# A change to a kernel

A Trainium2 kernel in Tile for eight cores. Each change is traced through the code before it is run; then its result is given, and at the end why.

## The inputs

From the reference program:

~~~python
D_MODEL = 1024
BATCH = 1
SEQ = 512
DEPTH = 1
N_HEADS = 8
HEAD_DIM = 64
ATTN_WIDTH = N_HEADS * HEAD_DIM
IDX_HEADS = 4
IDX_DIM = 64
TOPK_MAX = 256
Q_BLOCK = 128
POOL_WINDOWS = (2, 4, 8, 16)
POOL_GROUPS = 4
POOL_GROUP_DIM = 128
POOL_WIDTH = POOL_GROUPS * POOL_GROUP_DIM
D_FF = 2816
CONV_WIDTH = 3
EPS = 1e-6
N_MOD = 6
IN_SIZES = (ATTN_WIDTH, ATTN_WIDTH, ATTN_WIDTH,
            IDX_HEADS * IDX_DIM, IDX_DIM, IDX_HEADS,
            POOL_WIDTH,
            D_MODEL, D_MODEL)
IN_TOTAL = sum(IN_SIZES)
kernel_name = "hybrid_dsa_pool_convffn_block"
_drawn_inputs = setup_float32
def setup_float32(seed: int = 0) -> dict:
    key = jax.random.key(0)
    ks = jax.random.split(key, 20)
    f = jnp.float32
    D = D_MODEL
    nrm = lambda k, shape, fan: jax.random.normal(k, shape, f) * (fan ** -0.5)
    return {
        "x": jax.random.normal(ks[0], (BATCH, SEQ, D), f),
        "c": jax.random.normal(ks[1], (BATCH, D), f),
        "w_ada": nrm(ks[2], (DEPTH, D, N_MOD * D), D) * 0.5,
        "b_ada": jax.random.normal(ks[3], (DEPTH, N_MOD * D), f) * 0.02,
        "norm1_g": 1.0 + 0.05 * jax.random.normal(ks[4], (DEPTH, D), f),
        "w_in": nrm(ks[5], (DEPTH, D, IN_TOTAL), D),
        "q_norm_g": 1.0 + 0.05 * jax.random.normal(ks[6], (DEPTH, HEAD_DIM), f),
        "k_norm_g": 1.0 + 0.05 * jax.random.normal(ks[7], (DEPTH, HEAD_DIM), f),
        "w_attn_br": nrm(ks[8], (DEPTH, ATTN_WIDTH, D), ATTN_WIDTH),
        "w_pool_grp": nrm(ks[9], (DEPTH, POOL_GROUPS, POOL_GROUP_DIM, POOL_GROUP_DIM), POOL_GROUP_DIM),
        "pool_scale": 1.0 + 0.1 * jax.random.normal(ks[10], (DEPTH, POOL_WIDTH), f),
        "w_pool_br": nrm(ks[11], (DEPTH, POOL_WIDTH, D), POOL_WIDTH),
        "w_out": nrm(ks[12], (DEPTH, D, D), D),
        "norm2_g": 1.0 + 0.05 * jax.random.normal(ks[13], (DEPTH, D), f),
        "w_up": nrm(ks[14], (DEPTH, D, 2 * D_FF), D),
        "conv_w": nrm(ks[15], (DEPTH, CONV_WIDTH, 2 * D_FF), CONV_WIDTH),
        "conv_b": jax.random.normal(ks[16], (DEPTH, 2 * D_FF), f) * 0.02,
        "w_down": nrm(ks[17], (DEPTH, D_FF, D), D_FF),
    }
def setup_float32(seed=0):
    import zlib
    import numpy as np
    out = dict(_drawn_inputs(seed))
    spreads = {}
    factors = {'norm1_g': 3.005,
     'q_norm_g': 8.0,
     'k_norm_g': 8.0,
     'pool_scale': 3.569,
     'norm2_g': 3.736,
     'conv_b': 8.0}
    for name, (base, spread) in spreads.items():
        noise = np.random.default_rng([zlib.crc32(name.encode()), seed]).standard_normal(out[name].shape)
        drawn = base * np.exp(spread * noise) if base else spread * noise
        out[name] = __import__('jax').numpy.asarray(drawn.astype(out[name].dtype))
    for name, factor in factors.items():
        out[name] = (out[name] * factor).astype(out[name].dtype)
    return out
def setup_inputs():
    return {k: jnp.asarray(v).astype(jnp.bfloat16) for k, v in setup_float32(0).items()}
~~~

## The kernel

This version passes the check below. Parts that the changes do not touch are left out, as marked.

~~~python
import ml_dtypes
import numpy as np
import concourse.bass as bass
import concourse.tile as tile
from concourse import mybir
from concourse.libnrt import CoreAddress, get_dma_mask_from_physical, logical_to_physical_core_id
BF = mybir.dt.bfloat16
F32 = mybir.dt.float32
I16 = mybir.dt.int16
I32 = mybir.dt.int32
A = mybir.AluOpType
AF = mybir.ActivationFunctionType
X = mybir.AxisListType.X
ALL = ("core_a", "core_b", "hbm")
NEG = -1e30
MASKED = -1e37
TAKEN = -(2.0**126)
HUGE = 3e38
STEPS = (336.0, 48.0, 7.0, 1.0)
SPAN = 2352.0
KEY_UNIT = 2.0**111
EPS = 1e-6
def input_shard_spec():
    return {
        "x": (None, ALL, None),
        "c": (None, ALL),
        "w_ada": (None, ALL, None),
        "w_attn_br": (None, None, ALL),
        "w_pool_br": (None, None, ALL),
    }
def _constants():
# ... lines 32 to 38 left out
    search = np.concatenate([np.tile(eye2, (1, 2)), -1024 * eye2, TAKEN * eye2, later], 1)
# ... lines 40 to 77 left out
    return (
        base.astype(bf), band.astype(bf), causal.astype(bf), aug.astype(bf),
        np.tile(eye2, (1, 2)).astype(np.float32), search.astype(bf), sel,
    )
def _route_to_first(arm, sender=None):
    first = arm.logical - arm.logical % 8
    source = arm.logical if sender is None else first + sender
    src, dst = (logical_to_physical_core_id(c, arm.node_id_4) for c in (source, first))
    to = CoreAddress.from_physical(dst)
    return to.pnc, to.rid, get_dma_mask_from_physical(src, dst)
def kernel(tc: tile.TileContext, ins: dict, outs: list) -> None:
    nc = tc.nc
    V, S, T, P = nc.vector, nc.scalar, nc.tensor, nc.gpsimd
# ... lines 91 to 94 left out
    with tc.sbuf_pool(name="sb", bufs=1) as sb, tc.psum_pool(name="ps", bufs=1) as pp, tc.manual_schedule():
        def sbt(shape, dt, name, tag=None):
            return sb.tile(shape, dt, name=name, tag=tag or name)
        def bank(i, name, shape=(128, 512), dt=F32):
            return pp.tile(list(shape), dt, name=name, tag=f"bank{i}")
        def load(dst, src):
            nc.sync.dma_start(out=dst, in_=src)
# ... lines 102 to 113 left out
        S.dma_start(out=xo[:], in_=ins["x"][0])
# ... lines 115 to 118 left out
        def rows(name):
            return ins[name].rearrange("o (k p) -> (o k) p", p=128)
        S.dma_start(out=veca[0:8, :], in_=rows("norm1_g"))
        S.dma_start(out=veca[8:56, :], in_=rows("b_ada"))
# ... lines 123 to 147 left out
        def gate(dst):
            P.memset(dst, 0.0)
        def load_heads():
            for i, off in enumerate((0, 512, 1024, 1860)):
                load(wq[:, :, 64 * i : 64 * i + 64], w_in[:, :, bass.ds(pid * 64 + off, 64)])
            load(causal[:], causal_d[bass.ds(pid, 1), :, :].rearrange("o p f -> (o p) f"))
# ... lines 154 to 162 left out
        def load_branches():
# ... lines 164 to 167 left out
            for j in range(3):
                load(cvv[2 + 2 * j : 4 + 2 * j, :], cwd[j, :, bass.ds(pid * 352, 352)])
            for i, off in enumerate((2372, 3396)):
                load(wg[:, :, 128 * i : 128 * i + 128], w_in[:, :, bass.ds(pid * 128 + off, 128)])
            load(wgrp[:], ins["w_pool_grp"][0].rearrange("g c d -> c g d"))
# ... lines 173 to 181 left out
        def load_down(j, parts):
            n = 128 if j < 2 else 96
            for c in parts:
                load(wd[j][0:n, 2 * c : 2 * c + 2, :], w_down[128 * j : 128 * j + n, 2 * c : 2 * c + 2, :])
        mg1 = sbt([128, 8, 16], F32, "mg1")
        mg2 = sbt([128, 8, 32], F32, "mg2")
        hT = sbt([128, 8, 8, 64], BF, "hT")
        kiT = sbt([128, 8, 2, 64], BF, "kiT")
# ... lines 190 to 192 left out
        mT = sbt([128, 8, 64], BF, "mT")
        h2T = [sbt([128, 8, 64 * n], BF, f"h2T{i}") for i, n in enumerate((2, 2, 4))]
        actA = [sbt([128, 8, 64], BF, f"actA{j}") for j in range(3)]
        ends = (slice(0, 256), slice(256, 512))
        fall = [sbt([128, 8, cs.stop - cs.start], BF, f"fall{c}") for c, cs in enumerate(ends)]
        shared = [mg1, mg2, hT, kiT, pooled, mk, oall, mT, *h2T, *actA, *fall]
        G = [list(range(8))]
        with tc.collective(replica_groups=G, shared_outs=[t[:] for t in shared], sems=19) as cc:
            sems = list(cc.sems)
            warm_count = [0]
            def warm(b, n):
                warm_count[0] += 1
                t = bank(b, f"warm{warm_count[0]}")
                for _ in range(n):
                    T.matmul(t[:], lhsT=zero[:, 0:128], rhs=zero[:], start=True, stop=True)
            def send(dst, src, pattern="R p f -> S p R f"):
                s = sems.pop(0)
                return dst, s, cc.remote_dma_broadcast_einops(dst, src, remote_sem=s, repeat=pattern)
            def send_all(dst, src):
                s = sems.pop(0)
                return dst, s, cc.remote_dma_broadcast_einops(dst, src, remote_sem=s, rearrange="R p S f -> S p R f")
            def recv(handle):
                dst, s, inc = handle
                cc.wait_inc(s, inc, acquire=[dst])
            warm(7, 8)
            sc32 = sbt([128, 1], F32, "sc32")
            S.activation(sc32[:], ct[:], AF.Silu)
# ... lines 220 to 222 left out
            def mod_partials(ps, first, n):
                for t in range(n):
                    for h in range(2):
                        T.matmul(
                            ps[:, t : t + 1], lhsT=wa[:, 128 * (first + t) : 128 * (first + t) + 128],
                            rhs=scp[:, h : h + 1], start=h == 0, stop=h == 1,
                        )
# ... lines 230 to 234 left out
            mp1 = sbt([128, 16], F32, "mp1")
            V.tensor_reduce(out=mp1[:], in_=psm[:].rearrange("p (t h) -> p t h", h=2), op=A.add, axis=X)
            x_mg1 = send(mg1[:], mp1[:])
            gate(widx[0:1, 4, 0:1])
            load(widx[:, 4:8, :], w_in[:, 4:8, 1536:1860])
# ... lines 240 to 250 left out
            P.tensor_tensor(out=rstd[:], in0=ms[:], in1=mhalf[0:64, 0:1], op=A.pow)
            recv(x_mg1)
            i2w = sbt([128, 4, 128], BF, "i2w")
            for i, step in enumerate(STEPS):
                P.tensor_scalar(out=i2w[:, i, :], in0=i2f[:], scalar1=step, scalar2=0.0, op0=A.mult, op1=A.add)
            dg = sbt([64, 2, 64], BF, "dg")
# ... lines 257 to 261 left out
            T.transpose(psv[:], veca[:], ident[0:56, 0:56])
            vt = sbt([128, 56], F32, "vt")
            S.copy(vt[:], psv[:])
            sizes = (5, 3)
            def block(tiles, k):
                i = int(k >= sizes[0])
                o = 64 * (k - i * sizes[0])
                return tiles[i][:, o : o + 64]
            psx = [bank(b, f"psx{i}", (128, 64 * n)) for i, (b, n) in enumerate(zip((1, 5), sizes))]
            for k in range(8):
                for h in range(2):
                    T.matmul(
                        block(psx, k), lhsT=xo[:, 128 * k : 128 * k + 128], rhs=dg[:, h, :], start=h == 0, stop=h == 1
                    )
            warm(7, 5)
            mod1 = sbt([128, 16], F32, "mod1")
            V.tensor_reduce(out=mod1[:], in_=mg1[:].rearrange("p r t -> p t r"), op=A.add, axis=X)
            V.tensor_tensor(out=mod1[:], in0=mod1[:], in1=vt[:, 8:24], op=A.add)
            a1 = sbt([128, 8], F32, "a1")
            V.scalar_tensor_tensor(
                out=a1[:], in0=mod1[:, 8:16], scalar=1.0, in1=vt[:, 0:8], op0=A.add, op1=A.mult
            )
            h32, hhi, hlo = [
                [sbt([128, 64 * n], dt, f"{name}{i}") for i, n in enumerate(sizes)]
                for name, dt in (("h32", F32), ("hhi", BF), ("hlo", BF))
            ]
            def spread(column, n):
                return column.rearrange("p (k o) -> p k o", o=1).to_broadcast([128, n, 64])
# ... lines 290 to 296 left out
            for k in range(5, 8):
                S.activation(
                    block(h32, k), block(psx, k), AF.Identity, scale=a1[:, k : k + 1], bias=mod1[:, k : k + 1]
                )
            S.copy(hhi[1][:], h32[1][:])
            V.tensor_tensor(out=hlo[1][:], in0=h32[1][:], in1=hhi[1][:], op=A.subtract)
            parts = [(src, k) for src in (hhi, hlo) for k in range(8)]
            def rows_of(src, k):
                return block(src, k)
            psk = bank(2, "psk", (128, 64))
            psi = [bank(b, f"psi{m}", (128, 64)) for m, b in enumerate((0, 4))]
            psw = bank(3, "psw", (128, 4))
            def index_keys(which):
                for n in which:
                    src, k = parts[n]
                    for g in range(2):
                        T.matmul(
                            psk[64 * g : 64 * g + 64, :], lhsT=widx[:, k, 256:320], rhs=rows_of(src, k),
                            start=n == 0, stop=n == 15,
                        )
            def index_queries(m, which):
                for n in which:
                    src, k = parts[n]
                    T.matmul(
                        psi[m][:], lhsT=widx[:, k, 128 * m : 128 * m + 128], rhs=rows_of(src, k),
                        start=n == 0, stop=n == 15,
                    )
# ... lines 324 to 336 left out
            kp = sbt([128, 2, 64], BF, "kp")
            S.copy(kp[:, 0, :], psk[:])
            V.tensor_tensor(out=kp[:, 1, :], in0=psk[:], in1=kp[:, 0, :], op=A.subtract)
            x_ki = send(kiT[:].rearrange("p r h t -> p r (h t)"), kp[:].rearrange("p h t -> p (h t)"))
            x_h = [
                send(hT[:, 5 * i : 5 * i + n, :, :], hhi[i][:].rearrange("p (k t) -> p k t", k=n), "R p k t -> S p k R t")
                for i, n in enumerate(sizes)
            ]
            warm(7, 5)
            for g in range(2):
                rs = slice(64 * g, 64 * g + 64)
                for m in range(2):
                    S.copy(qb[rs, 0, m, rs], psi[m][rs, :])
                    V.tensor_tensor(out=qb[rs, 1, m, rs], in0=psi[m][rs, :], in1=qb[rs, 0, m, rs], op=A.subtract)
            S.activation(tiny[:], tiny[:], AF.Exp)
# ... lines 352 to 359 left out
            V.scalar_tensor_tensor(out=awp[:], in0=wp[:], scalar=-1.0, in1=wp[:], op0=A.mult, op1=A.max)
            recv(x_ki)
            for x in x_h:
                recv(x)
            gate(vecb[0:1, 0:1])
            load_branches()
            psl = [bank((5, 1)[j], f"psl{j}") for j in range(2)]
            for j in range(2):
                for n, (qh, kh) in enumerate(((0, 0), (1, 0), (0, 1))):
                    T.matmul(psl[j][:], lhsT=qb[:, qh, j, :], rhs=kiT[:, :, kh, :], start=n == 0, stop=n == 2)
            r0 = sbt([128, 512], F32, "r0", tag="s0")
# ... lines 371 to 377 left out
            def project(i, half):
                if i % 2 == 0 and half == 0:
                    psq[i // 2] = bank((0, 1)[i // 2], f"psq{i // 2}")
                p, o = psq[i // 2], 256 * (i % 2)
                for k in range(4 * half, 4 * half + 4):
                    T.matmul(
                        p[:, o : o + 256], lhsT=hT[:, k, 2 * i : 2 * i + 2, :].rearrange("p r t -> p (r t)"),
                        rhs=wq[:, k, :], start=k == 0, stop=k == 7,
                    )
            def squares(i):
                p, o = psq[i // 2], 256 * (i % 2)
                for j in range(2):
                    S.activation(
                        junk[:, 0:64], p[:, o + 64 * j : o + 64 * j + 64], AF.Square, accum_out=ssq[:, i, j : j + 1]
                    )
            def values(j):
                S.copy(
                    vu[:, 2 * j : 2 * j + 2, :], psq[j][:].rearrange("p (i c) -> p i c", i=2)[:, :, 128:256]
                )
            rq = sbt([128, 8], F32, "rq")
            rq2 = sbt([128, 8], F32, "rq2")
            def root(j):
                c = slice(4 * j, 4 * j + 4)
                P.tensor_scalar(
                    out=rq[:, c], in0=ssq[:, 2 * j : 2 * j + 2, :].rearrange("p i j -> p (i j)"), scalar1=1.0 / 64,
                    scalar2=EPS, op0=A.mult, op1=A.add,
                )
                P.tensor_tensor(out=rq2[:, c], in0=rq[:, c], in1=mhalf[:, c], op=A.pow)
            plo = sbt([64, 512], BF, "plo")
            x_pool = []
            def pool():
                psp = bank(4, "psp", (64, 512))
                for i in range(4):
# ... lines 411 to 414 left out
                    if i:
# ... lines 416 to 418 left out
                        )
                S.copy(plo[:], psp[:])
                x_pool.append(send(pooled[:], plo[:]))
            gq32 = sbt([64, 2], F32, "gq32")
            S.activation(gq32[:, 0:1], gqk[:, 0:1], AF.Copy, scale=0.125)
            S.copy(gq32[:, 1:2], gqk[:, 1:2])
            pst = []
            def scale(i):
                for j in range(2):
                    o = 256 * (i % 2) + 64 * j
                    S.activation(
                        qk[:, i, 64 * j : 64 * j + 64], psq[i // 2][:, o : o + 64], AF.Copy,
                        scale=rq2[:, 2 * i + j : 2 * i + j + 1],
                    )
            def turn(i):
                if not pst:
                    pst.append(bank(3, "pst", (64, 2, 512), BF))
                for j in range(2):
                    T.transpose(pst[0][:, j, 128 * i : 128 * i + 128], qk[:, i, 64 * j : 64 * j + 64], ident)
            def heads(j):
                S.activation((qT, kT)[j][0:64, :], pst[0][:, j, :], AF.Copy, scale=gq32[:, j : j + 1])
            vtb = sbt([128, 36], F32, "vtb")
            vt2, vt3 = vtb[:, 0:12], vtb[:, 12:36].rearrange("p (j r) -> p j r", j=3)
            def vectors():
                psv2 = bank(4, "psv2", (128, 36), BF)
                T.transpose(psv2[:, 0:12], vecb[:], ident[0:12, 0:12])
                for j in range(3):
                    n = 128 if j < 2 else 96
                    T.transpose(psv2[0:n, 12 + 8 * j : 20 + 8 * j], cvv[:, 128 * j : 128 * j + n], ident[0:8, 0:8])
                S.copy(vtb[:, 0:28], psv2[:, 0:28])
                S.copy(vtb[0:96, 28:36], psv2[0:96, 28:36])
            tg = sbt([128, 2, 512], F32, "tg")
            psg = {}
            def gates(j, first, last):
                if first == 0:
                    psg[j] = bank((7, 4)[j], f"psg{j}")
                for k in range(first, last):
                    T.matmul(
                        psg[j][:], lhsT=wg[:, k, 128 * j : 128 * j + 128], rhs=hT[:, k, :, :],
                        start=k == 0, stop=k == 7,
                    )
            def squash(j):
                S.activation(tg[:, j, :], psg[j][:], AF.Tanh, scale=0.5)
            wgT = sbt([128, 4, 128], BF, "wgT")
            wps = sbt([128, 4, 128], BF, "wps")
            def groups():
                psgt = bank(5, "psgt", (128, 4, 128), BF)
                for g in range(4):
                    T.transpose(psgt[:, g, :], wgrp[:, g, :], ident)
                S.copy(wgT[:], psgt[:])
            def scaled_branch():
                for g in range(4):
                    P.tensor_scalar(
                        out=wps[:, g, :], in0=wpb[:, g, :], scalar1=vt2[:, 8 + g : 9 + g], scalar2=0.0,
                        op0=A.mult, op1=A.add,
                    )
            pses = []
            weff = sbt([64, 8, 128], BF, "weff")
            def pool_weights(b):
                pse = bank((6, 5)[b], f"pse{b}", (64, 4, 128))
                for r in range(4):
                    g, h = (4 * b + r) // 2, r % 2
                    T.matmul(
                        pse[:, r, :], lhsT=wgT[:, g, 64 * h : 64 * h + 64], rhs=wps[:, g, :], start=True, stop=True
                    )
                pses.append(pse)
            def copy_weights():
                for b in range(2):
                    V.tensor_copy(weff[:, 4 * b : 4 * b + 4, :], pses[b][:])
            mp2 = sbt([128, 32], F32, "mp2")
            def rest_of_mod(q):
                mod_partials(pn[:, 8 + 8 * q : 16 + 8 * q], 16 + 8 * q, 8)
            pss = [bank(b, f"pss{c}", (128, 256)) for c, b in enumerate((6, 3))]
            halves = (slice(0, 256), slice(256, 512))
            for c, cs in enumerate(halves):
                T.matmul(pss[c][:], lhsT=i2b[0:64, :], rhs=causal[:, cs], start=True, stop=False)
                for j, r in enumerate((r0, r1)):
                    T.matmul(pss[c][:], lhsT=dwp[:, j, :], rhs=r[:, cs], start=False, stop=j == 1)
            most = sbt([128, 2], F32, "most")
            for j, r in enumerate((r0, r1)):
                V.tensor_reduce(out=most[:, j : j + 1], in_=r[:], op=A.max, axis=X)
            am = sbt([128, 2], BF, "am")
            V.tensor_tensor(out=am[:], in0=most[:], in1=awp[:], op=A.mult)
# ... lines 502 to 510 left out
            flip = sbt([128, 512], I16, "flip", tag="mg")
            key = sbt([128, 512], I16, "key", tag="h2")
            bound = sbt([128, 1], BF, "bound")
            kb = sbt([128, 1], F32, "kb")
# ... lines 515 to 517 left out
            def signs(c):
                S.activation(
                    ja[:, halves[c]], pss[c][:], AF.Sign, bias=csl[:, 32 * c : 32 * c + 1], scale=1.0 - 2 * c,
                    accum_out=sg[:, c : c + 1],
                )
            def flips(c):
                V.tensor_scalar(
                    out=flip[:, halves[c]], in0=sbf[:, halves[c]].bitcast(I16), scalar1=0.0, scalar2=32767.0,
                    op0=A.is_lt, op1=A.mult,
                )
            def keys(c):
                V.tensor_tensor(
                    out=key[:, halves[c]], in0=flip[:, halves[c]], in1=sbf[:, halves[c]].bitcast(I16),
                    op=A.bitwise_xor,
                )
            S.copy(sbf[:, halves[0]], pss[0][:])
            for c in range(2):
                signs(c)
# ... lines 536 to 562 left out
            def zeros1():
                V.tensor_scalar(out=z[:], in0=key[0:64, :], scalar1=0.0, scalar2=None, op0=A.is_equal)
                psz.append(bank(4, "psz", (128, 4, 64), BF))
                for j in range(4):
                    T.transpose(psz[0][:, j, :], z[:, 128 * j : 128 * j + 128], ident[0:64, 0:64])
            def zeros2():
                psr.append(bank(5, "psr", (64, 512)))
                for j in range(4):
                    T.matmul(
                        psr[0][:, 128 * j : 512], lhsT=zT[:, j, :], rhs=later[:, 0 : 512 - 128 * j],
                        start=j == 0, stop=False,
                    )
                T.matmul(psr[0][:], lhsT=cntz, rhs=z[:], start=False, stop=True)
                S.activation(zs[:], psr[0][:], AF.Sign, bias=rz[:], scale=-1.0)
            def zeros3():
                V.tensor_scalar(out=zsel[:], in0=zs[:], scalar1=0.0, scalar2=TAKEN, op0=A.max, op1=A.mult)
                P.tensor_tensor(out=work1[:], in0=work0[:], in1=zsel[:], op=A.add)
            key2 = sbt([64, 512], F32, "key2", tag="s0")
            def spread_keys():
                P.tensor_scalar(out=key2[:], in0=key[0:64, :], scalar1=-KEY_UNIT, scalar2=0.0, op0=A.mult, op1=A.add)
            gaps = [
                [lambda: S.copy(zT[:], psz[0][:]), lambda: squares(0), lambda: squares(1), lambda: root(0)],
                [zeros2, lambda: project(2, 0), lambda: values(0)],
                [lambda: project(2, 1), lambda: project(3, 0), lambda: rest_of_mod(0), lambda: squares(2)],
# ... lines 587 to 592 left out
            for i in range(4):
                acc = sbt([128, 3], F32, f"acc{i}")
                ind = sbt([128, 3], BF, f"ind{i}")
                S.activation(ja[:], key[:], AF.Sign, bias=t4[i][:, 2:3], scale=-1.0, accum_out=acc[:, 2:3])
                for c in range(2):
                    V.tensor_scalar(
# ... lines 599 to 607 left out
                        out=nz[:, 0:1], in0=pn[0:64, 1:2], scalar1=1.0, scalar2=csl[0:64, 1:2],
                        op0=A.not_equal, op1=A.mult,
                    )
                if i == 1:
                    for c, cs in enumerate(halves):
                        S.copy(work0[:, cs], pss[c][0:64, :])
                for step in gaps[i]:
                    step()
                for c in range(3):
                    T.matmul(
                        pn[:, 2 + i : 3 + i], lhsT=i2w[:, i, :], rhs=ind[:, c : c + 1], start=c == 0, stop=c == 2
                    )
                if i == 1:
                    V.tensor_scalar(out=nz[:, 1:2], in0=nz[:, 0:1], scalar1=0.5 / KEY_UNIT, scalar2=None, op0=A.mult)
                if i == 2:
                    zeros3()
                if i < 3:
                    V.tensor_tensor(
                        out=t4[i + 1][:], in0=pre[:], in1=pn[:, 2 + i : 3 + i].to_broadcast([128, 4]), op=A.add
                    )
            hi = sbt([64, 1], F32, "hi")
            V.scalar_tensor_tensor(
                out=hi[:], in0=pn[0:64, 5:6], scalar=t4[3][0:64, 3:4], in1=nz[:, 0:1], op0=A.add, op1=A.mult
            )
            ch = sbt([64, 1], F32, "ch")
            S.activation(junk[0:64, 0:512], key2[:], AF.Sign, bias=hi[:], accum_out=ch[:])
            work = sbt([64, 512], F32, "work")
            V.scalar_tensor_tensor(out=work[:], in0=key2[:], scalar=hi[:], in1=work1[:], op0=A.add, op1=A.min)
            sent = sbt([64, 8], F32, "sent")
            m8 = sbt([64, 8], F32, "m8")
            V.max(m8[:], work[:])
            more = sbt([64, 3], F32, "more")
            P.tensor_scalar(
                out=more[:, 0:1], in0=ch[:], scalar1=256.0, scalar2=nz[:, 1:2], op0=A.subtract, op1=A.mult
            )
            P.tensor_scalar(
                out=sent[:], in0=csl[0:64, 24:32], scalar1=more[:, 0:1], scalar2=HUGE, op0=A.is_ge, op1=A.mult
            )
            V.tensor_scalar(out=more[:, 1:2], in0=more[:, 0:1], scalar1=8.0, scalar2=0.0, op0=A.subtract, op1=A.max)
            V.tensor_scalar(out=more[:, 2:3], in0=more[:, 0:1], scalar1=0.0, scalar2=-1.0, op0=A.min, op1=A.mult)
            V.tensor_tensor(out=m8[:], in0=m8[:], in1=sent[:], op=A.add)
            V.match_replace(work[:], m8[:], work[:], TAKEN)
            pool()
            scaled_branch()
            gates(0, 0, 4)
            rest_of_mod(1)
            for i in range(2):
                scale(i)
            for c in range(2):
                T.matmul(
                    pn[0:1, 7:8], lhsT=more[:, 1 + c : 2 + c], rhs=csl[0:64, 3:4], start=c == 0, stop=c == 1
                )
            gates(0, 4, 6)
            for i in range(2):
                turn(i)
            gates(0, 6, 8)
            flag = sbt([1, 1], I32, "flag")
            S.activation(flag[:], pn[0:1, 7:8], AF.Copy)
            for i in range(2, 4):
                scale(i)
            for i in range(2, 4):
                turn(i)
            for j in range(2):
                heads(j)
            squash(0)
            pool_weights(0)
            pool_weights(1)
            gates(1, 0, 3)
            mask = sbt([64, 512], BF, "mask")
            def make_mask():
                V.scalar_tensor_tensor(
                    out=mask[:], in0=work[:], scalar=csl[0:64, 2:3], in1=causal[:, 512:1024], op0=A.is_gt, op1=A.max,
                )
            make_mask()
            wide = nc.values_load(flag[:], engines=[mybir.EngineType.DVE], min_val=0, max_val=65535)
            with tc.If(wide > 0):
                for i in range(16):
                    src = work0 if i == 0 else work
                    V.max(m8[:], src[:])
                    V.match_replace(work[:], m8[:], src[:], TAKEN)
                make_mask()
            x_mk = send(mk[:], mask[:])
            gate(wout[0:1, 0, 0:1])
            load(wout[:], ins["w_out"][0].rearrange("(k p) n -> p k n", p=128))
            copy_weights()
            pssc = [bank(b, f"pssc{i}") for i, b in enumerate((7, 3, 0, 1))]
            for i in (3, 2, 1, 0):
                w = 128 * (i + 1)
                T.matmul(pssc[i][:, 0:w], lhsT=qT[:, 128 * i : 128 * i + 128], rhs=kT[:, 0:w], start=True, stop=False)
            recv(x_mk)
            for i in (3, 2, 1, 0):
                w = 128 * (i + 1)
                for h in range(2):
                    T.matmul(
                        pssc[i][64 * h : 64 * h + 64, 0:w], lhsT=negi[0:64, :], rhs=mk[:, 2 * i + h, 0:w],
                        start=False, stop=True,
                    )
            def pool_branch(which):
                for r in which:
                    T.matmul(psyp[:], lhsT=weff[:, r, :], rhs=pooled[:, r, :], start=r == 0, stop=r == 7)
            gates(1, 3, 8)
            rest_of_mod(2)
            rest_of_mod(3)
            pexp = sbt([128, 4, 512], BF, "pexp")
            nmax = sbt([128, 4], F32, "nmax")
            rsum = sbt([128, 4], F32, "rsum")
            rinv = sbt([128, 4], F32, "rinv")
            dgr = sbt([128, 4, 128], BF, "dgr")
            pT = sbt([128, 4, 4, 128], BF, "pT")
            pso = [bank((7, 3)[h], f"pso{h}", (128, 256)) for h in range(2)]
            ob = sbt([128, 256], BF, "ob")
            for i in (3, 2, 1, 0):
                w = 128 * (i + 1)
                V.tensor_reduce(out=nmax[:, i : i + 1], in_=pssc[i][:, 0:w], op=A.max, axis=X, negate=True)
                S.activation(
                    pexp[:, i, 0:w], pssc[i][:, 0:w], AF.Exp, bias=nmax[:, i : i + 1],
                    accum_out=rsum[:, i : i + 1],
                )
            pspt = {}
            def invert(i):
                V.reciprocal(rinv[:, i : i + 1], rsum[:, i : i + 1])
                V.tensor_scalar(out=dgr[:, i, :], in0=ident, scalar1=rinv[:, i : i + 1], scalar2=None, op0=A.mult)
            def flip_p(i):
                pspt[i] = bank((6, 1, 0, 6)[i], f"pspt{i}", (128, 4, 128))
                for j in range(i + 1):
                    T.matmul(
                        pspt[i][:, j, :], lhsT=pexp[:, i, 128 * j : 128 * j + 128], rhs=dgr[:, i, :],
                        start=True, stop=True,
                    )
            def attend(i):
                rs = slice(64 * (i // 2), 64 * (i // 2) + 64)
                for j in range(i + 1):
                    T.matmul(
                        pso[i // 2][rs, 128 * (i % 2) : 128 * (i % 2) + 128],
                        lhsT=vu[:, j, 0:64], rhs=pT[:, i, j, :], start=j == 0, stop=j == i,
                    )
            def send_o(h):
                rs = slice(64 * h, 64 * h + 64)
                V.tensor_copy(ob[rs, :], pso[h][rs, :])
                return send(oall[rs], ob[rs, :])
            for i in (3, 2, 1):
                invert(i)
                flip_p(i)
            V.tensor_copy(pT[:, 3, :, :], pspt[3][:])
            recv(x_pool[0])
            psyp = bank(5, "psyp")
            pool_branch(range(2))
            for i in (2, 1):
                S.copy(pT[:, i, 0 : i + 1, :], pspt[i][:, 0 : i + 1, :])
            S.copy(mp2[:], pn[:, 8:40])
            x_mg2 = send(mg2[:], mp2[:])
            attend(3)
            attend(2)
            invert(0)
            x_o = [send_o(1)]
            flip_p(0)
            S.copy(pT[:, 0, 0, :], pspt[0][:, 0, :])
            attend(1)
            attend(0)
            x_o.append(send_o(0))
            squash(1)
            pool_branch(range(2, 8))
            gate(wd[0][0:1, 0, 0:1])
            load_down(0, range(1))
            S.activation(tiny[:], tiny[:], AF.Silu)
            recv(x_mg2)
            mod2 = sbt([128, 32], F32, "mod2")
            V.tensor_reduce(out=mod2[:], in_=mg2[:].rearrange("p r t -> p t r"), op=A.add, axis=X)
            V.tensor_tensor(out=mod2[:], in0=mod2[:], in1=vt[:, 24:56], op=A.add)
            b2 = mod2[:, 8:16]
            a2 = sbt([128, 8], F32, "a2")
            V.scalar_tensor_tensor(
                out=a2[:], in0=mod2[:, 16:24], scalar=1.0, in1=vt2[:, 0:8], op0=A.add, op1=A.mult
            )
            gb = sbt([128, 2, 8], BF, "gb")
            S.activation(gb[:, 0, :], mod2[:, 0:8], AF.Copy, scale=0.5)
            S.copy(gb[:, 1, :], mod2[:, 24:32])
            grow = sbt([128, 2, 512], F32, "grow")
            def gate_rows(j):
                psgr = bank((3, 7)[j], f"psgr{j}")
                for h in range(2):
                    for k in range(4):
                        T.matmul(
                            psgr[64 * h : 64 * h + 64, 128 * k : 128 * k + 128],
                            lhsT=gb[:, j, 4 * h + k : 4 * h + k + 1].to_broadcast([128, 64]),
                            rhs=ident, start=True, stop=True,
                        )
                S.copy(grow[:, j, :], psgr[:])
            for j in range(2):
                gate_rows(j)
            yp = sbt([128, 512], F32, "yp")
            V.scalar_tensor_tensor(out=yp[:], in0=tg[:, 1, :], scalar=1.0, in1=psyp[:], op0=A.add, op1=A.mult)
            mg = sbt([128, 512], BF, "mg")
            mt = sbt([128, 512], F32, "mt")
            for h, x in zip((1, 0), x_o):
                recv(x)
                psy = bank((6, 4)[h], f"psy{h}", (128, 256))
                for r in range(8):
                    T.matmul(
                        psy[:], lhsT=wbr[64 * h : 64 * h + 64, r, :], rhs=oall[64 * h : 64 * h + 64, r, :],
                        start=r == 0, stop=r == 7,
                    )
                cs = slice(256 * h, 256 * h + 256)
                V.scalar_tensor_tensor(
                    out=mt[:, cs], in0=tg[:, 0, cs], scalar=1.0, in1=psy[:], op0=A.add, op1=A.mult
                )
                (V, P)[h].tensor_tensor(out=mg[:, cs], in0=mt[:, cs], in1=yp[:, cs], op=A.add)
            x_m = send_all(mT[:], mg[:].rearrange("p (s t) -> p s t", s=8))
            warm(2, 4)
            recv(x_m)
            gate(wd[0][0:1, 2, 0:1])
            load_down(0, range(1, 4))
            gate(wd[1][0:1, 0, 0:1])
            load_down(1, range(1))
            cuts = (slice(0, 200), slice(200, 400), slice(400, 512))
            pso2 = [bank((0, 1, 4)[c], f"pso2{c}", (128, cs.stop - cs.start)) for c, cs in enumerate(cuts)]
            for c, cs in enumerate(cuts):
                for k in range(8):
                    for h in range(2):
                        T.matmul(
                            pso2[c][64 * h : 64 * h + 64, :], lhsT=mT[:, k, :],
                            rhs=wout[:, k, 512 * h + cs.start : 512 * h + cs.stop], start=k == 0, stop=k == 7,
                        )
            warm(6, 4)
            x1 = sbt([128, 512], F32, "x1")
            x1b = sbt([128, 512], BF, "x1b")
            xg = sbt([128, 512], F32, "xg", tag="s0")
            ss2 = sbt([128, 3], F32, "ss2")
            for c, cs in enumerate(cuts):
                V.tensor_tensor(out=xg[:, cs], in0=grow[:, 0, cs], in1=pso2[c][:], op=A.mult)
                V.tensor_tensor(out=x1b[:, cs], in0=xg[:, cs], in1=xh[:, cs], op=A.add)
                if c < 2:
                    S.activation(junk[:, cs], x1b[:, cs], AF.Square, accum_out=ss2[:, c : c + 1])
                else:
                    V.scalar_tensor_tensor(
                        out=junk[:, cs], in0=x1b[:, cs], scalar=1.0, in1=x1b[:, cs], op0=A.mult, op1=A.mult,
                        accum_out=ss2[:, c : c + 1],
                    )
            pss2 = bank(5, "pss2", (128, 1))
            for c in range(3):
                T.matmul(pss2[:], lhsT=i2f[:], rhs=ss2[:, c : c + 1], start=c == 0, stop=c == 2)
            rstd2 = sbt([128, 1], F32, "rstd2")
            ms2 = sbt([128, 1], F32, "ms2")
            V.tensor_scalar(out=ms2[:], in0=pss2[:], scalar1=1.0 / 1024, scalar2=EPS, op0=A.mult, op1=A.add)
            P.tensor_tensor(out=rstd2[:], in0=ms2[:], in1=mhalf[:, 0:1], op=A.pow)
            warm(6, 3)
            dg2 = sbt([128, 64], BF, "dg2")
            V.tensor_scalar(out=dg2[:], in0=i2, scalar1=rstd2[:], scalar2=None, op0=A.mult)
            h2 = sbt([128, 8, 64], BF, "h2")
            x_h2 = []
            psh = [bank((2, 3)[odd], f"psh{odd}", (128, 4, 64)) for odd in range(2)]
            for k in range(8):
                T.matmul(
                    psh[k % 2][:, k // 2, :],
                    lhsT=x1b[64 * (k // 4) : 64 * (k // 4) + 64, 128 * (k % 4) : 128 * (k % 4) + 128],
                    rhs=dg2[64 * (k // 4) : 64 * (k // 4) + 64, :], start=True, stop=True,
                )
                if k % 2:
                    S.activation(
                        h2[:, k, :], psh[1][:, k // 2, :], AF.Identity, scale=a2[:, k : k + 1], bias=b2[:, k : k + 1]
                    )
                else:
                    V.tensor_scalar(
                        out=h2[:, k, :], in0=psh[0][:, k // 2, :], scalar1=a2[:, k : k + 1], scalar2=b2[:, k : k + 1],
                        op0=A.mult, op1=A.add,
                    )
            for t, first, n in zip(h2T, (0, 2, 4), (2, 2, 4)):
                x_h2.append(send(t[:], h2[:, first : first + n, :].rearrange("p k t -> p (k t)")))
            for x in x_h2:
                recv(x)
            wd.append(sbt([128, 8, 1024], BF, "wd2", tag="wout"))
            gate(wd[1][0:1, 2, 0:1])
            load_down(1, range(1, 4))
            gate(wd[2][0:1, 0, 0:1])
            load_down(2, range(4))
            P.tensor_tensor(out=x1[:], in0=xg[:], in1=xh[:], op=A.add)
            warm(6, 6)
            pid2 = nc.partition_id(engines=[mybir.EngineType.SP, mybir.EngineType.Activation])
            psu = {}
            order = [(j, h) for j in range(3) for h in range(2)]
            for b, jh in zip((0, 4, 5, 6, 7, 1), order):
                psu[jh] = bank(b, f"psu{jh[0]}{jh[1]}")
            chunk_of = (0, 0, 1, 1, 2, 2, 2, 2)
            def up(jh, ks, dst=None, blocks=slice(0, 8)):
                j, h = jh
                n = 128 if j < 2 else 96
                c0 = 352 * h + 128 * j
                for k in ks:
                    i = chunk_of[k]
                    o = 64 * (k - chunk_of.index(i))
                    T.matmul(
                        psu[jh][0:n, :] if dst is None else dst, lhsT=wup[:, k, c0 : c0 + n],
                        rhs=h2T[i][:, blocks, o : o + 64], start=k == 0, stop=k == 7,
                    )
            act = sbt([128, 3, 512], BF, "act", tag="wg")
            cva = sbt([128, 6, 512], F32, "cva", tag="wa")
            saa = sbt([128, 2, 512], F32, "saa", tag="pexp")
            x_a = {}
            for j in range(3):
                for h in range(2):
                    n = 128 if j < 2 else 96
                    S.activation(
                        cva[0:n, 2 * j + h, 0:2], zero[0:n, 0:2], AF.Identity, bias=vt3[0:n, j, h : h + 1]
                    )
            def oldest(j, h, u, lo=0, hi=512):
                n = 128 if j < 2 else 96
                end = min(hi + 2, 512)
                S.activation(
                    cva[0:n, 2 * j + h, lo + 2 : end], u[0:n, 0 : end - 2 - lo], AF.Identity,
                    scale=vt3[0:n, j, 2 + h : 3 + h], bias=vt3[0:n, j, h : h + 1],
                )
            def newer(j, h, u, lo=0, hi=512):
                n = 128 if j < 2 else 96
                for ahead, row in ((1, 4), (0, 6)):
                    c = slice(lo + ahead, min(hi + ahead, 512))
                    t = cva[0:n, 2 * j + h, c]
                    V.scalar_tensor_tensor(
                        out=t, in0=u[0:n, 0 : c.stop - c.start], scalar=vt3[0:n, j, row + h : row + h + 1], in1=t,
                        op0=A.mult, op1=A.add,
                    )
            def silu(j):
                n = 128 if j < 2 else 96
                S.activation(saa[0:n, j % 2, :], cva[0:n, 2 * j, :], AF.Silu)
            def product(engine, j, lo, hi):
                n = 128 if j < 2 else 96
                engine.tensor_tensor(
                    out=act[0:n, j, lo:hi], in0=saa[0:n, j % 2, lo:hi], in1=cva[0:n, 2 * j + 1, lo:hi], op=A.mult
                )
            def send_act(j):
                n = 128 if j < 2 else 96
                x_a[j] = send_all(actA[j][0:n], act[0:n, j, :].rearrange("p (s t) -> p s t", s=8))
            psd = [bank(b, f"psd{c}", (128, ends[c].stop - ends[c].start)) for c, b in enumerate((2, 3))]
            def down(j, pieces, blocks):
                n = 128 if j < 2 else 96
                for r in blocks:
                    for c in pieces:
                        for h in range(2):
                            o = 512 * h
                            T.matmul(
                                psd[c][64 * h : 64 * h + 64, :], lhsT=actA[j][0:n, r, :],
                                rhs=wd[j][0:n, r, o + ends[c].start : o + ends[c].stop],
                                start=(j == 0 and r == 0), stop=(j == 2 and r == 7),
                            )
            for ks in (range(0, 2), range(2, 4), range(4, 8)):
                for h in range(2):
                    up((0, h), ks)
            def whole(j, h):
                oldest(j, h, psu[(j, h)])
                newer(j, h, psu[(j, h)])
            for h in range(2):
                whole(0, h)
            silu(0)
            for h in range(2):
                up((1, h), range(8))
                whole(1, h)
                if h == 0:
                    product(P, 0, 0, 512)
                    send_act(0)
            silu(1)
            for h in range(2):
                late = bank((0, 4)[h], f"psu2{h}b", (128, 192))
                up((2, h), range(8), psu[(2, h)][0:96, 0:320], slice(0, 5))
                up((2, h), range(8), late[0:96, :], slice(5, 8))
                parts = ((psu[(2, h)], 0, 320), (late, 320, 512))
                for u, lo, hi in parts:
                    oldest(2, h, u, lo, hi)
                if h:
                    silu(2)
                for u, lo, hi in parts:
                    newer(2, h, u, lo, hi)
                    if h and lo == 0:
                        product(P, 2, 0, 320)
                if h == 0:
                    product(P, 1, 0, 512)
                    send_act(1)
            product(V, 2, 320, 512)
            send_act(2)
            every = range(8)
            recv(x_a[0])
            down(0, range(2), every)
            recv(x_a[1])
            down(1, range(1), every)
            down(1, range(1, 2), range(0, 3))
            recv(x_a[2])
            down(2, range(1), every)
            down(1, range(1, 2), range(3, 8))
            down(2, range(1, 2), every)
            fin = sbt([128, 512], F32, "fin", tag="r1")
            finb = sbt([128, 512], BF, "finb")
            for c, cs in enumerate(ends):
                V.tensor_tensor(out=fin[:, cs], in0=grow[:, 1, cs], in1=psd[c][:], op=A.mult)
                V.tensor_tensor(out=finb[:, cs], in0=fin[:, cs], in1=x1[:, cs], op=A.add)
            last = [sems.pop(0) for _ in ends]
            for arm in tc.SwitchCoreId([mybir.EngineType.Pool]):
                rank = arm.logical % 8
                pid0, rid, engines = _route_to_first(arm)
                for c, cs in enumerate(ends):
                    cc.remote_dma(
                        fall[c][:, rank, :], finb[:, cs], remote_sem=last[c], pid=pid0, routing_id=rid,
                        dma_engine_mask=engines,
                    )
                if rank == 0:
                    total = sum(_route_to_first(arm, r)[2].bit_count() for r in range(8))
                    for c in range(2):
                        cc.wait_inc(last[c], total, acquire=[fall[c][:]])
            od = out[0].rearrange("(r t) (h f) -> h t r f", t=64, h=2)
            with tc.If(pid2 == 0):
                for c, cs in enumerate(ends):
                    for h, queue in enumerate((nc.sync, S)):
                        queue.dma_start(out=od[h, :, :, cs], in_=fall[c][64 * h : 64 * h + 64, :, :])
~~~

## The check

Each version is built for the chip and then run in the instruction-level simulator with its race detector on. The run must end, and the outputs must be finite and agree with the reference within bounds. A version can fail by a data race, a semaphore race, a deadlock, NaN or inf, wrong values, a read of memory that it has not written, or a refusal by the build. The simulator fills memory that was never written with NaN and refuses most reads of bytes that still belong to an earlier tile. Tile gives a tile its slot at its first write; tiles of one tag take their slots in the order in which the code first writes them, while other ready work may be reordered; a deadlock over slots is found when the kernel is built. The race detector takes semaphore waits and drains, with what follows from them, as order. Queue order serves between TensorE's matmuls and transposes, except in the row-tile case below; on another engine it does not order a compute instruction's write after an earlier compute instruction's read, whatever the distance. It also counts as data races, when nothing orders them, two engines on one PSUM bank and 32-partition quadrant, reads included; two matmuls from different row tiles of one tiling mode into one bank and quadrant; and two Pool instructions in which different Q7 cores both read or both write the same 16 partitions, the cores being counted from each operand's start partition. A wait on an engine's compute instruction covers its earlier compute instructions. Most reads of SBUF or PSUM bytes last written under another tensor's name are refused, padding included.

## Change 1, to the kernel above

~~~diff
--- before.py
+++ after.py
@@ -755,7 +755,6 @@
             for i in (2, 1):
                 S.copy(pT[:, i, 0 : i + 1, :], pspt[i][:, 0 : i + 1, :])
             S.copy(mp2[:], pn[:, 8:40])
-            x_mg2 = send(mg2[:], mp2[:])
             attend(3)
             attend(2)
             invert(0)
@@ -765,23 +764,12 @@
             attend(1)
             attend(0)
             x_o.append(send_o(0))
+            x_mg2 = send(mg2[:], mp2[:])
             squash(1)
             pool_branch(range(2, 8))
             gate(wd[0][0:1, 0, 0:1])
             load_down(0, range(1))
             S.activation(tiny[:], tiny[:], AF.Silu)
-            recv(x_mg2)
-            mod2 = sbt([128, 32], F32, "mod2")
-            V.tensor_reduce(out=mod2[:], in_=mg2[:].rearrange("p r t -> p t r"), op=A.add, axis=X)
-            V.tensor_tensor(out=mod2[:], in0=mod2[:], in1=vt[:, 24:56], op=A.add)
-            b2 = mod2[:, 8:16]
-            a2 = sbt([128, 8], F32, "a2")
-            V.scalar_tensor_tensor(
-                out=a2[:], in0=mod2[:, 16:24], scalar=1.0, in1=vt2[:, 0:8], op0=A.add, op1=A.mult
-            )
-            gb = sbt([128, 2, 8], BF, "gb")
-            S.activation(gb[:, 0, :], mod2[:, 0:8], AF.Copy, scale=0.5)
-            S.copy(gb[:, 1, :], mod2[:, 24:32])
             grow = sbt([128, 2, 512], F32, "grow")
             def gate_rows(j):
                 psgr = bank((3, 7)[j], f"psgr{j}")
@@ -793,10 +781,11 @@
                             rhs=ident, start=True, stop=True,
                         )
                 S.copy(grow[:, j, :], psgr[:])
-            for j in range(2):
-                gate_rows(j)
             yp = sbt([128, 512], F32, "yp")
             V.scalar_tensor_tensor(out=yp[:], in0=tg[:, 1, :], scalar=1.0, in1=psyp[:], op0=A.add, op1=A.mult)
+            recv(x_mg2)
+            mod2 = sbt([128, 32], F32, "mod2")
+            V.tensor_reduce(out=mod2[:], in_=mg2[:].rearrange("p r t -> p t r"), op=A.add, axis=X)
             mg = sbt([128, 512], BF, "mg")
             mt = sbt([128, 512], F32, "mt")
             for h, x in zip((1, 0), x_o):
@@ -811,9 +800,22 @@
                 V.scalar_tensor_tensor(
                     out=mt[:, cs], in0=tg[:, 0, cs], scalar=1.0, in1=psy[:], op0=A.add, op1=A.mult
                 )
+                if h:
+                    V.tensor_tensor(out=mod2[:], in0=mod2[:], in1=vt[:, 24:56], op=A.add)
                 (V, P)[h].tensor_tensor(out=mg[:, cs], in0=mt[:, cs], in1=yp[:, cs], op=A.add)
             x_m = send_all(mT[:], mg[:].rearrange("p (s t) -> p s t", s=8))
-            warm(2, 4)
+            b2 = mod2[:, 8:16]
+            a2 = sbt([128, 8], F32, "a2")
+            V.scalar_tensor_tensor(
+                out=a2[:], in0=mod2[:, 16:24], scalar=1.0, in1=vt2[:, 0:8], op0=A.add, op1=A.mult
+            )
+            gb = sbt([128, 2, 8], BF, "gb")
+            S.activation(gb[:, 0, :], mod2[:, 0:8], AF.Copy, scale=0.5)
+            S.copy(gb[:, 1, :], mod2[:, 24:32])
+            warm(2, 2)
+            for j in range(2):
+                gate_rows(j)
+            warm(2, 2)
             recv(x_m)
             gate(wd[0][0:1, 2, 0:1])
             load_down(0, range(1, 4))
@@ -855,20 +857,21 @@
             V.tensor_scalar(out=dg2[:], in0=i2, scalar1=rstd2[:], scalar2=None, op0=A.mult)
             h2 = sbt([128, 8, 64], BF, "h2")
             x_h2 = []
-            psh = [bank((2, 3)[odd], f"psh{odd}", (128, 4, 64)) for odd in range(2)]
+            psh = [bank(b, f"psh{i}", (128, 2, 64)) for i, b in enumerate((2, 3, 1, 7))]
             for k in range(8):
                 T.matmul(
-                    psh[k % 2][:, k // 2, :],
+                    psh[2 * (k // 4) + k % 2][:, k // 2 % 2, :],
                     lhsT=x1b[64 * (k // 4) : 64 * (k // 4) + 64, 128 * (k % 4) : 128 * (k % 4) + 128],
                     rhs=dg2[64 * (k // 4) : 64 * (k // 4) + 64, :], start=True, stop=True,
                 )
+            for k in range(8):
                 if k % 2:
                     S.activation(
-                        h2[:, k, :], psh[1][:, k // 2, :], AF.Identity, scale=a2[:, k : k + 1], bias=b2[:, k : k + 1]
+                        h2[:, k, :], psh[1 + 2 * (k // 4)][:, k // 2 % 2, :], AF.Identity, scale=a2[:, k : k + 1], bias=b2[:, k : k + 1]
                     )
                 else:
                     V.tensor_scalar(
-                        out=h2[:, k, :], in0=psh[0][:, k // 2, :], scalar1=a2[:, k : k + 1], scalar2=b2[:, k : k + 1],
+                        out=h2[:, k, :], in0=psh[2 * (k // 4)][:, k // 2 % 2, :], scalar1=a2[:, k : k + 1], scalar2=b2[:, k : k + 1],
                         op0=A.mult, op1=A.add,
                     )
             for t, first, n in zip(h2T, (0, 2, 4), (2, 2, 4)):
~~~

### Trace

1. The hunks, in order.
 - Hunk 1 removes `x_mg2 = send(mg2[:], mp2[:])` from its place after the `mp2` copy.
 - Hunk 2 puts that send after `x_o.append(send_o(0))`. It drops `recv(x_mg2)` and the `mod2`, `b2`, `a2` and `gb` block.
 - Hunk 3 drops the early `gate_rows` loop (banks 3, 7) and puts `recv(x_mg2)` and the `mod2` reduce after `yp`.
 - Hunk 4 puts the `vt` add under `if h:`, places `a2`, `gb` and `gate_rows` after `send_all(mT...)`, and splits `warm(2, 4)` into two `warm(2, 2)`.
 - Hunk 5 splits `psh` from two (128,4,64) tiles in banks 2, 3 into four (128,2,64) tiles in banks 2, 3, 1, 7, and makes eight matmuls precede eight evacuations.

2. Semaphores for the moved send. `send` does `sems.pop(0)`, so the pops now run `x_o` h=1, `x_o` h=0, `x_mg2`, where `x_mg2` was first. The number of pops is unchanged, so the 19 semaphores suffice exactly as before. Every core runs the same Python, so each core's handle names the same semaphore for the same destination. Each semaphore still has one broadcast and one `wait_inc`, so no two increments can meet one wait.

3. Can the later send hang the eight cores? Each core's `x_mg2` needs `S.copy(mp2[:], pn[:, 8:40])`, still printed before it, and whatever precedes the send in issue order: `send_o(1)` and `send_o(0)`. Those need `ob`, hence `pso`, hence `attend`, `pT`, `pexp`, `vu` and the `pool_branch(range(2))` matmuls ahead of them on TensorE. The latest receives in that chain are `x_mk` and `x_pool[0]`, whose sends come earlier on every core. Nothing there reads `mg2`, `mod2`, `grow` or `gb`, so no cycle crosses the cores.

4. Receive order. `recv(x_mg2)` now precedes `recv(x)` for `x_o`, and all three were sent before any of these waits. VectorE's reduce of `mg2` then stands ahead of `mt` in its queue. `mg2` on any core depends on no core's `mt`, so the delay ends.

5. `mod2` by hand. The reduce writes all 32 columns from `mg2`, which has been received. The loop is `zip((1, 0), x_o)`. On the first trip h=1, so `mt` columns 256 to 511 are made, then the add `mod2 + vt[:, 24:56]`, then `mg` on Pool. On the second trip h=0 and `if h` is false. Is the bias added twice or never? It runs exactly once, and on the trip before `b2`, `a2` and `gb` read it. Both inputs start at partition 0 in SBUF, so the Trainium skill's warning about VectorE inputs in different quadrants is not met. The reduce-to-add dependence is on a named tile, and Tile generates its semaphore.

6. Names and operands. `vt2` was written by `vectors()`, whose call is not printed; its reader only moves later, so the writes still precede it. `b2` and `a2` are first used in the `h2` block, after the new definitions. `gb` is written in both rows: `[:, 0, :]` from `mod2[:, 0:8]`, `[:, 1, :]` from `mod2[:, 24:32]`. `gate_rows` is defined before its call and closes over `gb`, which exists by then. `grow` is read first in `xg = grow[:, 0, cs] * pso2`, after both `S.copy(grow[:, j, :], psgr[:])`; row 1 is read at the very end.

7. Banks for the moved `gate_rows`. Bank 3 held `pso1` and bank 7 held `pso0`; both are evacuated by the `V.tensor_copy(ob...)` of `send_o`, printed before. `psy1` is in bank 4 and `psy0` in bank 6, disjoint from 3 and 7. On TensorE the order is now `psy`, warm in bank 2, `psgr0`, `psgr1`, warm, `pso2` (0, 1, 4). `psgr` waits for `gb` on ScalarE, which waits for the VectorE add, which waits only for `mg2` and `vt`. None of these needs a later TensorE instruction.

8. Bank 2. The first `warm(2, 2)` takes the slot that the old `warm(2, 4)` took. The second is a new tile in bank 2, after the first, both written only by TensorE. `warm` always uses start and stop and nothing reads its output, so there is no stale read. `psh0` then follows in bank 2.

9. `psh` indices by hand.
 - k=0: tile 0, column block 0. k=1: tile 1, block 0.
 - k=2: tile 0, block 1. k=3: tile 1, block 1.
 - k=4: tile 2, block 0. k=5: tile 3, block 0.
 - k=7: tile 2·1+1=3, block 7//2%2=1.
 The reads use `1 + 2 * (k // 4)` for odd k and `2 * (k // 4)` for even k, with the same block: k=5 reads tile 3 block 0, k=6 tile 2 block 1. Every block read was written under that name.

10. With all matmuls ahead of the reads, do row tiles meet in one bank? The `lhsT` starts at partition 0 for k<4 and at 64 for k≥4, two row tiles of one mode. The Trainium skill's PSUM page says such writes into one bank and quadrant collide and queue order does not help. Here k<4 writes only banks 2 and 3, and k≥4 only banks 1 and 7. The split by `k // 4` keeps them apart; the old two tiles in this new order would have mixed them.

11. Engines within a bank. VectorE reads tiles 0 and 2 (banks 2, 1), ScalarE tiles 1 and 3 (banks 3, 7). A read of tile 0 block 0 at k=0 could run beside the k=2 matmul into bank 2, but that matmul precedes the read in program order, and Tile serializes same-bank pairs of two engines within a tensor. `start=True` on the second block clears bits of the bank, not data, and nothing accumulates there.

12. Slots around banks 1 and 7. Bank 1 held `pso2[1]`, last read by the `xg` multiply at c=1, before `x1b` is complete; next comes `psu[(2, 1)]`, first written after the `h2` evacuations. Bank 7 held `psgr1`, read by the `grow` copy; next is `psu[(2, 0)]`. Banks 2 and 3 pass to `psd`, later still. First-write order per tag stays linear. `pss2` (bank 5) and `warm(6, …)` touch none of these.

13. Pool. Its compute operands are unchanged: `gate` memsets, then `mg` for h=1, reading `mt` and `yp` from partition 0. The core mapping is the same, and `yp` is still produced before.

14. Weighing. `_constants`, `load_branches`, `load_heads` and `pool` are partly unseen but untouched. The riskiest new access is the run of eight matmuls from two row tiles with no read between them; `psh[2 * (k // 4) + k % 2]` closes it by giving each row tile its own banks. No fault was met, so the forecast is that the version ends with the right values.

Verdict before the run: it passes the check (chance of passing: 93 in 100).

### Result

The version passed the check.

## Why change 1 passed

A near version failed with a data race:

~~~text
concourse.bass_interp.WorkerRaceCondition: Worker process crashed during simulation: 1 (exit code 1), 2 (exit code 1), 3 (exit code 1), 4 (exit code 1), 5 (exit code 1), 6 (exit code 1), 7 (exit code 1), 8 (exit code 1)
[cut]
~~~

From that version to this one:

~~~diff
--- before.py
+++ after.py
@@ -858,8 +858,8 @@
             h2 = sbt([128, 8, 64], BF, "h2")
             x_h2 = []
-            psh = [bank((2, 3)[odd], f"psh{odd}", (128, 4, 64)) for odd in range(2)]
+            psh = [bank(b, f"psh{i}", (128, 2, 64)) for i, b in enumerate((2, 3, 1, 7))]
             for k in range(8):
                 T.matmul(
-                    psh[k % 2][:, k // 2, :],
+                    psh[2 * (k // 4) + k % 2][:, k // 2 % 2, :],
                     lhsT=x1b[64 * (k // 4) : 64 * (k // 4) + 64, 128 * (k % 4) : 128 * (k % 4) + 128],
                     rhs=dg2[64 * (k // 4) : 64 * (k // 4) + 64, :], start=True, stop=True,
@@ -868,9 +868,9 @@
                 if k % 2:
                     S.activation(
-                        h2[:, k, :], psh[1][:, k // 2, :], AF.Identity, scale=a2[:, k : k + 1], bias=b2[:, k : k + 1]
+                        h2[:, k, :], psh[1 + 2 * (k // 4)][:, k // 2 % 2, :], AF.Identity, scale=a2[:, k : k + 1], bias=b2[:, k : k + 1]
                     )
                 else:
                     V.tensor_scalar(
-                        out=h2[:, k, :], in0=psh[0][:, k // 2, :], scalar1=a2[:, k : k + 1], scalar2=b2[:, k : k + 1],
+                        out=h2[:, k, :], in0=psh[2 * (k // 4)][:, k // 2 % 2, :], scalar1=a2[:, k : k + 1], scalar2=b2[:, k : k + 1],
                         op0=A.mult, op1=A.add,
                     )
~~~

The place most likely to break was the run of eight `psh` matmuls with no evacuation between them. Their `lhsT=x1b[64 * (k // 4) : 64 * (k // 4) + 64, ...]` starts at partition 0 for k=0 to 3 and at 64 for k=4 to 7: two row tiles of one tiling mode. The PSUM skill page says different row tiles may not access one bank at the same time and leaves the order to software; the check says queue order does not serve across row tiles.

The line that keeps it right is `psh[2 * (k // 4) + k % 2]`, with banks `(2, 3, 1, 7)`. Row tile 0 writes banks 2 and 3 only, row tile 64 writes 1 and 7 only.

The near version had the same matmul loop but `psh[k % 2][:, k // 2, :]` in banks 2 and 3. There k=2 (row 0) and k=4 (row 64) follow each other into bank 2, and k=3 and k=5 into bank 3. The printed message says only `WorkerRaceCondition` on all eight workers; these are the likely pairs. In the kernel before the change, the same two banks served, but each matmul was followed by its evacuation, which Tile's same-bank serialization placed between a bank's row-0 and row-64 writes.

On a chip. No chip run of this version is shown, and a pass in the simulator leaves that open.

The trace in hindsight. The forecast was right, and step 10 decided it: it separated the row tiles by bank and said that the old two tiles in the new order would have mixed them, which the near version's race bears out.

Misleading, step 4: "`recv(x_mg2)` now precedes `recv(x)` for `x_o`". It preceded them before the change too. The rest of the step holds: `cc.wait_inc` itself holds no engine, but the reduce reads `mg2`, so it waits, and `mt` stands behind it on VectorE.

False, step 2: "Each semaphore still has one broadcast and one `wait_inc`, so no two increments can meet one wait". Each broadcast's semaphore collects increments from all eight senders before its one wait is met, and the two semaphores in `last` serve `cc.remote_dma`, not a broadcast. What keeps the waits apart is that each transfer pops a semaphore of its own.

False, step 7: the VectorE add "waits only for `mg2` and `vt`". Those are its data, but in VectorE's in-order queue it also stands behind the `mt` of h=1, which reads `psy1`. No cycle follows, since the `psy1` matmuls precede `psgr0` on TensorE.

Step 5 is right: "then `mg` on Pool" for h=1 holds, since `(V, P)[1]` is P; the order and single add recount correctly.

Step 6 rested on the unprinted call of `vectors()`. The result settles that doubt, and the bank and slot doubts of steps 7, 8 and 12 in the simulator.

To carry over. When matmuls of one tiling mode whose `lhsT` starts at different partitions are issued without the evacuations that stood between them, check that no two row tiles write one PSUM bank and quadrant unless a wait or an explicit drain orders them, because TensorE queue order does not separate row tiles of one tiling mode.
